# A change to a kernel

A Trainium2 kernel in raw Bass. Each change is traced through the code before it is run; then its result is given, and at the end why.

## The inputs

From the reference program:

~~~python
D_MODEL = 1024
BATCH = 1
SEQ = 512
DEPTH = 2
CONV_DIM = 512
CONV_WIDTH = 3
RET_HEADS = 4
RET_HEAD_DIM = 128
RET_DIM = RET_HEADS * RET_HEAD_DIM
GLA_HEADS = 4
GLA_KEY_HEAD_DIM = 64
GLA_VAL_HEAD_DIM = 128
GLA_KEY_DIM = GLA_HEADS * GLA_KEY_HEAD_DIM
GLA_VAL_DIM = GLA_HEADS * GLA_VAL_HEAD_DIM
GLA_GATE_RANK = 16
GLA_GATE_TAU = 16.0
N_BRANCHES = 3
CHUNK = 64
D_FF = (((8 * D_MODEL + 2) // 3 + 255) // 256) * 256
ROPE_BASE = 10000.0
EPS = 1e-6
IN_COLS = 3 * CONV_DIM + 4 * RET_DIM + 2 * GLA_KEY_DIM + 2 * GLA_VAL_DIM + GLA_GATE_RANK + N_BRANCHES * D_MODEL
DEPTH_2 = 1
HEAD_DIM = 64
D_MIX = D_MODEL
N_HEADS_A = (D_MIX // 2) // HEAD_DIM
N_KV_A = 2
N_HEADS_B = (D_MIX // 2) // HEAD_DIM
DILATED_CONFIGS = ((128, 1), (512, 4), (2048, 16))
Q_BLOCK = 128
GRID_W = 64
ROPE_THETA = 10000.0
D_FF_2 = 2816
NEG_INF = -1e30
A_Q = N_HEADS_A * HEAD_DIM
A_KV = N_KV_A * HEAD_DIM
B_QKV = N_HEADS_B * HEAD_DIM
QKV_COLS = A_Q + 2 * A_KV + 3 * B_QKV
def setup_inputs(seed=0):
    out = dict(first_inputs(seed))
    for name, value in second_inputs(seed + 1).items():
        if name != "x":
            out[name + "_2"] = value
    return out
def setup_inputs(seed=0):
    import zlib
    import numpy as np
    out = dict(_drawn_inputs(seed))
    spreads = {}
    factors = {'ffn1_pre_g_2': 7.795,
     'ffn1_post_g_2': 8.0,
     'mix_pre_g_2': 4.294,
     'mix_post_g_2': 21.3,
     'q_norm_g_2': 8.0,
     'k_norm_g_2': 8.0,
     'ffn2_pre_g_2': 36.863,
     'ffn2_post_g_2': 51.389}
    for name, (base, spread) in spreads.items():
        noise = np.random.default_rng([zlib.crc32(name.encode()), seed]).standard_normal(out[name].shape)
        drawn = base * np.exp(spread * noise) if base else spread * noise
        out[name] = __import__('jax').numpy.asarray(drawn.astype(out[name].dtype))
    for name, factor in factors.items():
        out[name] = (out[name] * factor).astype(out[name].dtype)
    return out
~~~

## The kernel

This version passes the check below. Parts that the changes do not touch are left out, as marked.

~~~python
import math
from contextlib import ExitStack
import numpy as np
import concourse.bass as bass
from concourse import mybir
F32 = mybir.dt.float32
F32R = mybir.dt.float32r
I32 = mybir.dt.int32
U32 = mybir.dt.uint32
ACT = mybir.ActivationFunctionType
ALU = mybir.AluOpType
AX = mybir.AxisListType
CONSTS = 16 * 4
EXP_LN = "natural_log_exp_and_others"
P = 128
T = 512
TT = T // P
D = 1024
KD = D // P
LAYERS = 2
EPS = 1e-6
CONV, RET, GKEY, GVAL, RANK = 512, 512, 256, 512, 16
# ... lines 23 to 26 left out
NEG = -1e30
# ... lines 28 to 36 left out
X_PARTS = 4
LAST = len(LEVELS) - 1
# ... lines 39 to 94 left out
    def __init__(self, sem, per, credit=0):
        self.sem, self.per, self.credit = sem, per, credit
    def upto(self, inst, n):
        return inst * self.per + (self.credit + n)
class Use:
    def __init__(self, mem, drained, filled, n):
        self.mem, self.drained, self.filled, self.n = mem, drained, filled, n
def side_banks():
    layer = [("pre0", 7), ("tm0", 6), ("ga", 4), ("z0", 5), ("z1", 6)]
    layer += [(key, 4 + i % 4) for i, key in enumerate(k for n in range(len(LEVELS)) for k in level_keys(n))]
    layer += [("out0", 7), ("out1", 7), ("out2", 7), ("var0", 6), ("out3", 7), ("var1", 6), ("var2", 6), ("var3", 6)]
    for h in range(HEADS):
        layer += [(f"s{h}0", 4), (f"s{h}1", 5), (f"s{h}2", 6)]
        if h >= 1:
            layer += [(f"out{3 + h}", 7)]
# ... lines 110 to 116 stand in the diff
    second += [("post3a", 7), ("post3b", 7), ("pre4", 7), ("post4a", 7), ("post4b", 7)]
    table, used = {}, [0] * 8
    for key, b in layer:
        table[key] = (b, used[b])
        used[b] += 1
    per = list(used)
    used = [LAYERS * n for n in per]
    for key, b in second:
        table[key] = (b, used[b])
        used[b] += 1
    return table, per
def build(nc, dram):
    ctx = ExitStack()
    with ctx:
        top = [(nc.sbuf_base + 127) // 128 * 128]
        def place(name, shape, dt=F32, offset=None):
            size = 4 * math.prod(shape[1:])
            if offset is None:
                offset = top[0]
                top[0] += (size + 31) // 32 * 32
                assert top[0] <= nc.sbuf_usable_end, name
            return nc.alloc_sbuf_tensor_at(name, shape, dt, offset=offset)
        x = place("x", [P, KD, T])
        u_hi_at = top[0]
        u_hi = place("u_hi", [P, KD, T], F32R)
        u_lo = place("u_lo", [P, KD, T], F32R)
        raw = place("raw", [P, RAW, BLK])
        w_hi = place("w_hi", [P, RING, BLK], F32R)
        w_lo = place("w_lo", [P, RING, BLK], F32R)
        sq_consts = place("sq_consts", [P, N_SQ, P])
        gla_masks = place("gla_masks", [P, len(MASKED), HALF])
        ret_cos = place("ret_cos", [P, T])
        ret_sin = place("ret_sin", [P, T])
        r = place("r", [P, T])
        r_tm = place("r_tm", [P, TT])
        acc = place("acc", [P, T])
        par_all = place("par_all", [P, LAYERS, N_PAR])
# ... lines 154 to 161 stand in the diff
        row_inv = place("row_inv", [P, 4])
        wait_cell = place("wait_cell", [P, 40])
        scratch_at = top[0]
        S = [place(f"scratch{i}", [P, T]) for i in range(5)]
        arena = top[0]
        KB = 1024
        place("arena", [P, 88 * KB // 4])
        def region(name, shape, kb, dt=F32):
            assert kb * KB + 4 * math.prod(shape[1:]) <= 88 * KB, name
            return place(name, shape, dt, arena + int(kb * KB))
        sq_x = region("sq_x", [P, KD, T], 0)
        mix_out = region("mix_out", [P, KD, T], 0)
        ffn_out = place("ffn_out", [P, KD, T], F32, u_hi_at)
        ya_hi = region("ya_hi", [P, 4, T], 0, F32R)
        ya_lo = region("ya_lo", [P, 4, T], 8, F32R)
        ga_w = region("ga_w", [P, KD, P], 16, F32R)
        s_diag = region("s_diag", [P, HEADS, T], 16)
# ... lines 179 to 184 stand in the diff
        g_k = region("g_k", [P, 2, T], 56)
        lev_e = region("lev_e", [P, 2, T], 60)
        lev_q = [region("lev_q0", [P, 2, T], 64), region("lev_q1", [P, 2, T], 44)]
# ... lines 188 to 215 left out
        a_hi = [region("a_q_hi", [P, 4, T], 36, F32R)[:, j, :] for j in range(4)] + [place("a_k_hi", [P, T], F32R, scratch_at)[:, :]]
# ... lines 217 to 222 left out
        bias = region("bias", [P, TT, T], 44)
# ... lines 224 to 231 left out
        ones_c = sq_consts[:, C_ONES, :]
        ident_c = sq_consts[:, C_IDENT, :]
# ... lines 234 to 254 left out
        drained = [sem(f"drained{b}") for b in range(8)]
        filled = [sem(f"filled{b}") for b in range(8)]
        def ev(name, per, credit=0):
            return Event(sem(name), per, credit)
# ... lines 259 to 263 left out
        r_done = ev("r_done", 3)
        out_sq = ev("out_sq", KD + 1)
        t_done = ev("t_done", 2 * (KD - 1))
# ... lines 267 to 274 stand in the diff
        z_exp = ev("z_exp", 2)
        z_ln = ev("z_ln", 2)
        z_log = ev("z_log", 2)
# ... lines 278 to 317 left out
        def side(key, li=None):
            b, n = side_table[key]
            return Use(ps[b], drained[b], filled[b], n if li is None else li * side_per[b] + n)
# ... lines 321 to 325 left out
        def one(i):
            return slice(i, i + 1) if isinstance(i, int) else bass.ds(i, 1)
        def token_half(hf):
            return slice(hf * TH, (hf + 1) * TH)
        def flat(t):
            return t[:, :].rearrange("p (o n) -> p o n", o=1)
# ... lines 332 to 347 left out
        def pe_values(pe, bl, p, ou, e, meanwhile=None):
            for q in range(4):
                s = bl.slot(p + q)
                pe.wait_ge(lo_split, bl.n(p + q) + (RAW + 1))
                for t in range(TT):
# ... lines 353 to 356 left out
                    tok = slice(t * P, (t + 1) * P)
# ... lines 358 to 366 left out
        def pe_values_side(pe, bl, p, meanwhile):
            for q in range(4):
                s = bl.slot(p + q)
                pe.wait_ge(lo_split, bl.n(p + q) + (RAW + 1))
                for t in range(TT):
# ... lines 372 to 376 left out
                    tok = slice(t * P, (t + 1) * P)
# ... lines 378 to 386 left out
        def pe_sums_pre(pe, key, s, li=None):
# ... lines 388 to 390 left out
            nc.tensor.matmul(use.mem[:, :], ones_c, acc[:, :], start=True, stop=True).then_inc(use.filled, 1)
        def pe_sums_half(pe, key, s, hf, paired, li=None):
# ... lines 393 to 428 left out
        def pe_down_end(pe, bl, p, ou, e, key, s, li=None):
            for hf in range(2):
# ... lines 431 to 435 left out
                for q, kn in enumerate(DOWN_K):
# ... lines 437 to 439 left out
                    for k in range(kn):
                        w = slice(k * P, (k + 1) * P)
                        mm = three(to[:, 0:TH], w_hi[:, b, w], w_lo[:, b, w], hid_hi[:, k0 + k, cols], hid_lo[:, k0 + k, cols],
                                   k0 + k == 0, k0 + k == FT - 1)
                        if hf == 1 and k0 + k == 2:
                            pe_sums_half(pe, key, s, 0, False, li)
# ... lines 446 to 450 left out
        def pe_project_end(pe, bl, p, ou, e, in_hi, in_lo, key, s, li=None):
            for hf in range(2):
                to, cols = ps[ou.bank(e + hf)], token_half(hf)
                pe.wait_ge(drained[ou.bank(e + hf)], ou.uses(e + hf) + 1)
                for i in range(2):
# ... lines 456 to 458 left out
                    for k in range(KD):
                        w = slice(k * P, (k + 1) * P)
                        mm = three(to[:, i * TH:(i + 1) * TH], w_hi[:, b, w], w_lo[:, b, w], in_hi[:, k, cols], in_lo[:, k, cols],
                                   k == 0, k == KD - 1)
                        if hf == 1 and i == 0 and k == 2:
                            pe_sums_half(pe, key, s, 0, True, li)
                    if hf == 1:
# ... lines 466 to 477 stand in the diff
            act.wait_ge(block_done, bl.n(p) + 1)
            nc.scalar.activation(w_hi[:, bl.slot(p), :], raw[:, bl.raw(p), :], ACT.Copy).then_inc(hi_split, 1)
        def dve_split(dve, bl, p):
            dve.wait_ge(hi_split, bl.n(p) + 1)
            nc.vector.tensor_tensor(w_lo[:, bl.slot(p), :], raw[:, bl.raw(p), :],
                                    w_hi[:, bl.slot(p), :].bitcast(F32), ALU.subtract).then_inc(lo_split, 1)
        def act_pre(act, s, gains, hf, a=0, b=KD):
            cols = token_half(hf)
            for i in range(a, b):
                k = K_ORDER[i]
                act.wait_ge(x_ready.sem, x_ready.upto(s, hf * KD + i + 1))
                nc.scalar.activation(u_hi[:, k, cols], x[:, k, cols], ACT.Copy, scale=gains[:, k:k + 1]).then_inc(u_hi_ev.sem, 1)
                if hf == 1:
                    nc.scalar.activation(sq_x[:, k, :], x[:, k, :], ACT.Square).then_inc(sq_done.sem, 1)
        def act_first(act, gains, tiles):
            for k in tiles:
                act.wait_ge(x_ready.sem, x_ready.upto(0, k + 1))
                nc.scalar.activation(u_hi[:, k, :], x[:, k, :], ACT.Copy, scale=gains[:, k:k + 1]).then_inc(u_hi_ev.sem, first_inc(k))
        def first_inc(k):
            return 1 if k < KD - 1 else 1 + KD
        def act_rsqrt(act, key, li=None, half=False):
            four = 4.0 if half else 1.0
            use = side(key, li)
            act.wait_ge(use.filled, use.n + 1)
            nc.scalar.activation(r[:, :], use.mem[:, :], ACT.Ln, scale=four / D, bias=four * EPS).then_inc(use.drained, 1)
            src = side(key, li)
            act.wait_ge(src.drained, src.n + 2)
            nc.scalar.activation(r[:, :], r[:, :], ACT.Exp, scale=-0.5).then_inc(r_done.sem, 1)
        def act_rsqrt_half(act, key, hf, li=None, half=False):
            four, cols = 4.0 if half else 1.0, token_half(hf)
            use = side(key + "ab"[hf], li)
            act.wait_ge(use.filled, use.n + 1)
            nc.scalar.activation(r[:, cols], use.mem[:, 0:TH], ACT.Ln, scale=four / D, bias=four * EPS).then_inc(use.drained, 1)
            src = side(key + "ab"[hf], li)
            act.wait_ge(src.drained, src.n + 2)
            nc.scalar.activation(r[:, cols], r[:, cols], ACT.Exp, scale=-0.5).then_inc(r_done.sem, 1)
        def act_join_ffn(act, s, f, bl, ou, key, li, half, gains):
# ... lines 515 to 520 left out
            act_rsqrt_half(act, key, 0, li, half)
# ... lines 522 to 530 left out
            act_rsqrt_half(act, key, 1, li, half)
# ... lines 532 to 534 left out
        def act_join_mix(act, s, bl, p, ou, e, key, li, gains):
# ... lines 536 to 539 left out
            act_rsqrt_half(act, key, 0, li)
# ... lines 541 to 544 left out
            act.wait_ge(acc_done.sem, acc_done.upto(s, 13))
            nc.scalar.activation(sq_m[1][:, :], ps[ou.bank(e + KD - 1)][:, :], ACT.Square).then_inc(out_sq.sem, 1)
            act_pre(act, s + 1, gains, 0, 4, KD)
# ... lines 548 to 560 stand in the diff
            nc.vector.scalar_tensor_tensor(u_lo[:, k, cols], x[:, k, cols], gains[:, k:k + 1],
                                           u_hi[:, k, cols].bitcast(F32), ALU.mult, ALU.subtract).then_inc(u_lo_ev.sem, 1)
        def dve_first(dve, gains, k):
            dve.wait_ge(u_hi_ev.sem, u_hi_ev.upto(0, k + 1))
            nc.vector.scalar_tensor_tensor(u_lo[:, k, :], x[:, k, :], gains[:, k:k + 1],
                                           u_hi[:, k, :].bitcast(F32), ALU.mult, ALU.subtract).then_inc(u_lo_ev.sem, first_inc(k))
        def dve_squares(dve, s, order=K_ORDER):
            for k in range(1, KD):
# ... lines 569 to 571 left out
                nc.vector.tensor_tensor(acc[:, :], sq_x[:, order[0], :] if k == 1 else acc[:, :], sq_x[:, order[k], :],
# ... lines 573 to 578 left out
        def dve_out(dve, s, m, ou, e, gains, out):
            if m >= 2:
# ... lines 581 to 583 left out
                nc.vector.tensor_tensor(acc[:, :], sq_m[0][:, :] if m == 2 else acc[:, :], sq_m[(m - 1) % 2][:, :],
# ... lines 585 to 588 left out
        def dve_last_square(dve, s, n):
            dve.wait_ge(out_sq.sem, out_sq.upto(s, n))
            dve.wait_ge(acc_done.sem, acc_done.upto(s, 7 + n - 2))
            nc.vector.tensor_tensor(acc[:, :], acc[:, :], sq_m[(n - 1) % 2][:, :], ALU.add).then_inc(acc_done.sem, KD - n)
# ... lines 593 to 616 left out
        def dve_join_ffn(dve, s, f, bl, ou, gains, out, next_gains):
# ... lines 618 to 624 left out
            dve.wait_ge(r_done.sem, r_done.upto(s, 2))
            dve_half(dve, s, 0, out, gains, next_gains, {KD - 1: (use.mem[:, 0:TH], use.drained, use.n + 2)},
                     {3: (bl, p + 1), 5: (bl, p + 2)})
            dve.wait_ge(r_done.sem, r_done.upto(s, 3))
# ... lines 629 to 632 left out
        def dve_join_mix(dve, s, bl, p, ou, e, gains, out, next_gains):
# ... lines 634 to 637 left out
            for hf in range(2):
                use = result(ou, e + KD - 2 + hf)
                late = {KD - 2: (use.mem[:, 0:TH], None, 0), KD - 1: (use.mem[:, TH:T], use.drained, use.n + 2)}
                dve.wait_ge(r_done.sem, r_done.upto(s, 2 + hf))
# ... lines 642 to 646 left out
        def pe_ffn(pe, s, f, bl, ou, pre, post, li=None, more=True):
# ... lines 648 to 671 left out
        def act_ffn(act, s, f, bl, ou, pre, post, li=None, half=False, next_gains=None):
            def up(j):
                b, o = turn(bl, ou, j, N_UP, N_UP)
                for i in range(2):
# ... lines 676 to 686 left out
                    nc.scalar.activation(hid_hi[:, one(j * 2 + i), :], flat(f_a[i]), ACT.Copy).then_inc(hid_hi_ev.sem, 1)
# ... lines 688 to 697 left out
        def dve_ffn(dve, s, f, bl, ou, post_gains, next_gains=None):
            def up(j):
                b, o = turn(bl, ou, j, N_UP, N_UP)
                for i in range(2):
                    if not isinstance(j, int) or i > 0:
                        dve_split(dve, b, 2 * i + AHEAD)
                    else:
                        dve_split(dve, b, 1 + AHEAD)
                        dve.wait_ge(r_done.sem, r_done.upto(s, 1))
# ... lines 707 to 718 left out
                    nc.vector.tensor_tensor(hid_lo[:, one(j * 2 + i), :], flat(f_a[i]),
                                            hid_hi[:, one(j * 2 + i), :].bitcast(F32), ALU.subtract).then_inc(hid_lo_ev.sem, 1)
# ... lines 721 to 744 left out
        def tok(i, n=1):
            return slice(i * P, (i + n) * P)
# ... lines 747 to 767 left out
        def _(sp):
            sp.dma_start(par2[:, :], dram["par2"]).then_inc(gains_in, 16)
            def load(bl, p, col, size):
                if isinstance(col, int):
                    src = dram["weights"][:, col:col + size]
                else:
                    src = dram["weights"][:, bass.ds(sp.snap(col), size)]
                sp.wait_ge(lo_split, bl.n(p) + 1)
                sp.dma_start(raw[:, bl.raw(p), 0:size], src).then_inc(raw_in[bl.raw(p)], 16)
# ... lines 777 to 787 left out
            def x_load(i):
                part = slice(i * KD // X_PARTS, (i + 1) * KD // X_PARTS)
                sp.dma_start(x[:, part, :], dram["x"][:, part, :]).then_inc(x_in[i], 16)
# ... lines 791 to 796 left out
            for li in range(LAYERS):
                bl, col = Blocks(li * (N_LAYER // 4)), li * COLS_LAYER
                for i in range(N_HEAD):
                    if li > 0 or i >= 2:
                        load(bl, i, col + i * BLK, BLK)
                    if i == RV + 3:
                        src = side("out3", li)
                        sp.wait_ge(src.drained, src.n + 2)
# ... lines 805 to 819 left out
            for i in range(N_QKV + KD):
                load(bl, i, col + i * BLK, BLK)
                if i == RING:
                    sp.wait_ge(r_done.sem, r_done.upto(4, 3))
                    sp.dma_start(rope_tab[:, :, :], dram["rope_tab"]).then_inc(tables_in, 16)
                if i == N_QKV + AHEAD + RAW - 1:
                    sp.wait_ge(rope_y.sem, 13)
                    sp.dma_start(bias[:, :, :], dram["bias"]).then_inc(bias_in, 16)
# ... lines 828 to 863 left out
        def _(pe):
# ... lines 865 to 903 left out
            def gla_out(h, li):
                if h % 2 == 0:
                    for t in range(TT):
                        pe.wait_ge(drained[layer_outs(li).bank(GV + t)], layer_outs(li).uses(GV + t) + 2)
                    for hh in range(2):
                        src = side(f"gla{LAST}{h + hh}", li)
                        pe.wait_ge(src.drained, src.n + 2)
                use = side(f"out{h}", li)
                pe.wait_ge(use.drained, use.n + 1)
                def add(kt, qt, n, s, first=False, last=False):
                    return nc.tensor.matmul(use.mem[:, tok(qt, n)], g_v[:, kt, tok(h)], s, start=first, stop=last)
                for i in range(TT):
                    add(i, i, 1, s_diag[:, h, tok(i)], i == 0)
# ... lines 917 to 920 left out
            def ret_scores(h, li):
# ... lines 922 to 924 left out
                nc.tensor.matmul(use.mem[:, :], r_k[:, h, tok(0)], r_q[:, h, :], start=True, stop=True).then_inc(use.filled, 1)
                use = side(f"s{h}1", li)
                pe.wait_ge(use.drained, use.n + 1)
                nc.tensor.matmul(use.mem[:, 0:384], r_k[:, h, tok(1)], r_q[:, h, tok(1, 3)], start=True, stop=True)
                nc.tensor.matmul(use.mem[:, 384:512], r_k[:, h, tok(3)], r_q[:, h, tok(3)], start=True, stop=True).then_inc(use.filled, 1)
                use = side(f"s{h}2", li)
                pe.wait_ge(use.drained, use.n + 1)
                nc.tensor.matmul(use.mem[:, 0:256], r_k[:, h, tok(2)], r_q[:, h, tok(2, 2)], start=True, stop=True).then_inc(use.filled, 1)
            def ret_out(h, li):
                for i in range(3):
                    src = side(f"s{h}{i}", li)
                    pe.wait_ge(src.drained, src.n + 2)
# ... lines 937 to 941 left out
                for kt, a, b in ((0, 0, 512), (1, 512, 896), (2, 896, 1152), (3, 1152, 1280)):
                    mm = nc.tensor.matmul(use.mem[:, tok(kt, TT - kt)], r_v[:, kt, tok(h)], s[:, a:b], start=kt == 0, stop=kt == 3)
                mm.then_inc(use.filled, 1)
            def head_var(n, li):
# ... lines 946 to 948 left out
                nc.tensor.matmul(use.mem[:, :], ones_c, sq_h[n % 2][:, :], start=True, stop=True).then_inc(use.filled, 1)
            def layer(li):
                bl, ou, s = Blocks(li * (N_LAYER // 4)), layer_outs(li), li * 2
                def project(i):
                    pe_block(pe, bl, i, ou, i, u_hi, u_lo)
                def sums_k(k):
# ... lines 955 to 961 stand in the diff
                pe.wait_ge(use.drained, use.n + 1)
                for k in range(KD):
# ... lines 964 to 977 stand in the diff
                    if conv_level(i - 1):
                        level(conv_level(i - 1), li)
                project(RQ)
# ... lines 981 to 1022 left out
            for tiles in (range(0, 4), range(4, 6), range(6, 8)):
                for i in range(2):
# ... lines 1025 to 1028 left out
                    for k in tiles:
                        pe.wait_ge(u_lo_ev.sem, u_lo_ev.upto(0, k + 1))
                        w = slice(k * P, (k + 1) * P)
# ... lines 1032 to 1036 left out
            for li in range(LAYERS):
                layer(li)
            bl, ou = Blocks(LAYERS * (N_LAYER // 4)), Outs(LAYERS * (OUT_LAYER // 4))
            pe_ffn(pe, 4, 2, bl, ou, "pre2", "post2")
            bl, ou = bl.on(N_FFN), ou.on(OUT_FFN)
            def q_var(i):
                pe.wait_ge(q_sq.sem, q_sq.upto(0, i + 1))
                use = side(f"qvar{i}")
                pe.wait_ge(use.drained, use.n + 1)
                nc.tensor.matmul(use.mem[:, :], sq_consts[:, C_BD64, :], sq_h[i % 2][:, :], start=True, stop=True).then_inc(use.filled, 1)
# ... lines 1047 to 1053 stand in the diff
                    pe.wait_ge(lo_split, bl.n(5) + (RAW + 1))
                    pe.wait_ge(drained[b], ou.uses(5) + 1)
                    for t in range(TT):
                        for k in range(KD):
                            mm = three(ps[b][:, tok(t)], u_hi[:, k, tok(t)], u_lo[:, k, tok(t)],
                                       w_hi[:, s, tok(k)], w_lo[:, s, tok(k)], k == 0, k == KD - 1)
                    mm.then_inc(block_done, 1)
                else:
# ... lines 1062 to 1067 stand in the diff
                if p == 16:
                    pe.wait_ge(qk_lo.sem, qk_lo.upto(0, 13))
                dense, t, _, it = attention_unit(2 * p)
# ... lines 1071 to 1075 left out
                for n, (q, k) in enumerate(((q_hi, k_hi), (q_lo, k_hi), (q_hi, k_lo))):
                    for h in range(2):
                        rows = head_rows(h)
                        mm = nc.tensor.matmul(ps[ou.bank(E_SCORE + 2 * p + h)][:, :], q[rows, tok(it)], k[rows, :], start=n == 0, stop=n == 2)
# ... lines 1080 to 1084 left out
            def turn_probs(u):
# ... lines 1086 to 1088 left out
                for j in range(TT):
                    mm = nc.tensor.transpose(use.mem[:, tok(j)], prob[:, u % 4, tok(j)], ident_c)
                mm.then_inc(use.filled, 1)
            def weigh(p):
# ... lines 1093 to 1095 left out
                if p == 16:
                    for i in range(TT):
                        src = side(f"dv{i}")
                        pe.wait_ge(src.drained, src.n + 2)
                for h in range(2):
                    src = side(f"pt{2 * p + h}")
                    pe.wait_ge(src.drained, src.n + 2)
# ... lines 1103 to 1105 left out
                for j in range(TT):
                    for h in range(2):
                        v, c = (a_v, HD * h) if dense else (d_v, HD * (2 * t + h))
                        mm = nc.tensor.matmul(use.mem[head_rows(h), tok(it)], v[:, j, c:c + HD], prob_t[:, (2 * p + h) % 4, tok(j)],
# ... lines 1110 to 1131 left out
        def _(act):
            def head_copy(n, li):
# ... lines 1134 to 1138 left out
                nc.scalar.activation(y, use.mem[:, :], ACT.Copy).then_inc(use.drained, 1)
                src = side(f"out{n}", li)
                act.wait_ge(src.drained, src.n + 2)
                nc.scalar.activation(sq_h[n % 2][:, :], y, ACT.Square).then_inc(hn_sq.sem, 1)
            def head_rsqrt(n, li):
# ... lines 1144 to 1147 left out
                nc.scalar.activation(hn_r[:, n % 2, :], use.mem[:, :], ACT.Ln, scale=1.0 / P, bias=EPS).then_inc(use.drained, 1)
                src = side(f"var{n}", li)
                act.wait_ge(src.drained, src.n + 2)
                nc.scalar.activation(hn_r[:, n % 2, :], hn_r[:, n % 2, :], ACT.Exp, scale=-0.5).then_inc(hn_rr.sem, 1)
            def level_exp(n, li):
                act.wait_ge(lev_d.sem, lev_d.upto(li, n))
                nc.scalar.activation(both(lev_e), both(lev_e), ACT.Exp, scale=1.0 / 16).then_inc(lev_x.sem, 1)
            def take_off(n, li):
                for i, key in enumerate(level_keys(n)):
                    use = side(key, li)
                    act.wait_ge(use.filled, use.n + 1)
                    if n == LAST:
                        nc.scalar.activation(s_off[:, i, TH:3 * TH], use.mem[:, :], ACT.Copy).then_inc(use.drained, 1)
                    else:
                        nc.scalar.activation(s_off[:, 2 * i:2 * i + 2, 0:TH], by_head(use.mem), ACT.Copy).then_inc(use.drained, 1)
            def first_tap(i, ou, li):
# ... lines 1164 to 1167 left out
                nc.scalar.activation(c_a[:, :], c_z[:, 0:T], ACT.Copy, scale=par[:, P_CONV + c:P_CONV + c + 1]).then_inc(conv_a.sem, 1)
            def values(bl, p, ou, e, to, li, nth):
                for t in range(TT):
# ... lines 1171 to 1175 left out
                    nc.scalar.activation(to[:, t, :], use.mem[:, :], ACT.Copy, scale=r_tm[:, t:t + 1]).then_inc(use.drained, 1)
# ... lines 1177 to 1179 left out
            def y_high(n, li):
# ... lines 1181 to 1186 left out
                nc.scalar.activation(to[:, n % 4, :], of, ACT.Copy).then_inc(y_hi.sem, 1)
# ... lines 1188 to 1192 left out
                    act.dma_start(rot_s[to:to + HALF, i % 2, :], rot_in[of:of + HALF, i % 2, :]).then_inc(rot_moved[i % 2], 16)
            def layer(li):
                bl, ou, s = Blocks(li * (N_LAYER // 4)), layer_outs(li), li * 2
# ... lines 1196 to 1213 stand in the diff
                    nc.scalar.activation(z_a[t][:, :], z_a[t][:, :], ACT.Exp).then_inc(z_exp.sem, 1)
                for t in range(2):
                    act.wait_ge(z_exp.sem, z_exp.upto(li, t + 1))
                    nc.scalar.activation(z_a[t][:, :], z_a[t][:, :], ACT.Ln, bias=1.0).then_inc(z_ln.sem, 1)
                nc.scalar.activation(both(lev_q[1]), both(lev_q[0]), ACT.Copy).then_inc(zeroed.sem, 1)
                for i in range(12):
                    split(CV + i)
                    if i == 0:
                        act.wait_ge(cum_done.sem, cum_done.upto(li, 2))
                        nc.scalar.activation(both(lev_k[1]), both(lev_k[0]), ACT.Copy).then_inc(zeroed.sem, 1)
# ... lines 1224 to 1267 left out
                with act.Fori(0, GATE_TURNS) as j:
                    b, o = turn(bl.on(N_HEAD), ou.on(N_HEAD), j, N_GATE, N_GATE)
                    for i in range(N_GATE // 2):
# ... lines 1271 to 1274 left out
                        if i % 3 == 2:
# ... lines 1276 to 1278 left out
                            nc.scalar.activation(mg_hi[:, one(j * 2 + m), :], flat(mac[m]), ACT.Copy).then_inc(mg_hi_ev.sem, 1)
# ... lines 1280 to 1296 left out
            for to, name in ((par_all[:, :, :], "par_all"),
                             (sq_consts[:, :, :], "sq_consts"), (wa2_all[:, :, :], "wa2"), (gla_masks[:, :, :], "gla_masks")):
# ... lines 1299 to 1305 left out
            for li in range(LAYERS):
                layer(li)
            bl, ou = Blocks(LAYERS * (N_LAYER // 4)), Outs(LAYERS * (OUT_LAYER // 4))
            act_ffn(act, 4, 2, bl, ou, "pre2", "post2", half=True, next_gains=par2[:, H_MPRE:H_MPRE + KD])
# ... lines 1310 to 1313 left out
            def qk_high(j):
                act.wait_ge(rope_y.sem, rope_y.upto(0, j + 1))
                nc.scalar.activation(rope_parts(j)[0], rope_tile(j)[0], ACT.Copy).then_inc(qk_hi.sem, 1)
            def q_rsqrt(i):
                use = side(f"qvar{i}")
# ... lines 1319 to 1322 left out
                nc.scalar.activation(q_r[:, :], use.mem[:, :], ACT.Ln, scale=n / HD, bias=n * EPS).then_inc(use.drained, 1)
                src = side(f"qvar{i}")
                act.wait_ge(src.drained, src.n + 2)
                nc.scalar.activation(q_r[:, :], q_r[:, :], ACT.Exp, scale=-0.5).then_inc(q_rr.sem, 1)
            for i in range(18):
                if i > 1:
                    act_split(act, bl, i + AHEAD)
# ... lines 1330 to 1340 stand in the diff
                        last = nc.scalar.activation(a_v[:, t, :], use.mem[:, tok(t)], ACT.Copy, scale=r_tm[:, t:t + 1])
                    last.then_inc(use.drained, 1)
                if 1 <= i <= 5:
# ... lines 1344 to 1358 left out
            for t in range(TT):
                use = side(f"dv{t}")
                act.wait_ge(use.filled, use.n + 1)
                nc.scalar.activation(d_v[:, t, :], use.mem[:, :], ACT.Copy, scale=r_tm[:, t:t + 1]).then_inc(use.drained, 1)
            for p in range(33):
                for h in range(2):
                    u = 2 * p + h
                    if p < 32:
# ... lines 1367 to 1373 left out
                        nc.scalar.activation(prob[:, u % 4, :], ps[b][:, :], ACT.Exp, bias=row_max[:, u % 4:u % 4 + 1],
                                             scale=1.0 if p < 16 else -1.0, accum_out=row_sum[:, u % 4:u % 4 + 1]).then_inc(drained[b], 1)
                if p >= 1:
                    for h in range(2):
                        v = 2 * (p - 1) + h
                        if turned_by_act(v):
# ... lines 1380 to 1383 left out
                            nc.scalar.activation(prob_t[:, v % 4, :], use.mem[:, :], ACT.Copy).then_inc(use.drained, 1)
                if p >= 5 and p % 4 == 1 or p == 32:
# ... lines 1386 to 1388 left out
                    nc.scalar.activation(u_hi[:, g, :], use.mem[:, :], ACT.Copy).then_inc(hd_hi.sem, 1)
# ... lines 1390 to 1395 left out
        def _(dve):
            def exponents(n, li):
# ... lines 1398 to 1406 left out
                nc.vector.tensor_tensor(el, mid, cl, ALU.subtract).then_inc(lev_d.sem, 1)
            def decayed(n, li):
# ... lines 1409 to 1420 left out
                else:
                    for h in range(2):
                        rows = head_rows(h)
# ... lines 1424 to 1443 left out
            def y_low(n, li):
                dve.wait_ge(y_hi.sem, y_hi.upto(li, n + 1))
                hi, lo, of = ((ya_hi, ya_lo, c_a[:, :]), (yc_hi, yc_lo, y_c[:, n % 4, :]), (yb_hi, yb_lo, y_b[:, n % 4, :]))[n // 4]
                nc.vector.tensor_tensor(lo[:, n % 4, :], of, hi[:, n % 4, :].bitcast(F32), ALU.subtract).then_inc(y_lo.sem, 1)
            def conv(i, bl, ou, li):
                c, part = i // 3, i % 3
# ... lines 1450 to 1506 left out
                nc.vector.tensor_tensor(s[:, 896:1152], use.mem[:, 0:256], mask[:, 0:256], ALU.mult).then_inc(use.drained, 1)
            def layer(li):
                bl, ou, s = Blocks(li * (N_LAYER // 4)), layer_outs(li), li * 2
# ... lines 1510 to 1520 stand in the diff
                    if i == 0:
                        split(1)
                        dve.wait_ge(r_done.sem, r_done.upto(s, 1))
# ... lines 1524 to 1530 left out
                use = side("ga", li)
                dve.wait_ge(use.filled, use.n + 1)
# ... lines 1533 to 1538 stand in the diff
                    nc.vector.tensor_scalar(z_b[:, t, :], use.mem[:, :], par[:, P_BA + t:P_BA + t + 1], None, ALU.add).then_inc(use.drained, 1)
                for t in range(2):
                    src = side(f"z{t}", li)
                    dve.wait_ge(src.drained, src.n + 2)
                    nc.vector.scalar_tensor_tensor(z_a[t][:, :], z_b[:, t, :], -1.0, z_b[:, t, :], ALU.mult, ALU.min).then_inc(z_abs.sem, 1)
                select(0, li)
                for t in range(2):
                    dve.wait_ge(z_ln.sem, z_ln.upto(li, t + 1))
                    nc.vector.scalar_tensor_tensor(z_b[:, t, :], z_b[:, t, :], 0.0, z_a[t][:, :], ALU.min, ALU.subtract).then_inc(z_log.sem, 1)
                for t in range(2):
                    dve.wait_ge(z_log.sem, z_log.upto(li, t + 1))
                    nc.vector.tensor_tensor_scan(g_cum[:, t, :], ones_c[:, 0:1].to_broadcast([P, T]), z_b[:, t, :], 0.0,
# ... lines 1551 to 1622 left out
                with dve.Fori(0, GATE_TURNS) as j:
                    b, o = turn(bl.on(N_HEAD), ou.on(N_HEAD), j, N_GATE, N_GATE)
                    for i in range(N_GATE // 2):
# ... lines 1626 to 1641 left out
                        if branch == 2:
                            dve.wait_ge(mg_hi_ev.sem, mg_hi_ev.upto(li, j * 2 + (m + 1)))
                            nc.vector.tensor_tensor(mg_lo[:, one(j * 2 + m), :], flat(mac[m]),
                                                    mg_hi[:, one(j * 2 + m), :].bitcast(F32), ALU.subtract).then_inc(mg_lo_ev.sem, 1)
# ... lines 1646 to 1710 left out
            def qk_low(j):
                hi, lo = rope_parts(j)
                dve.wait_ge(qk_hi.sem, qk_hi.upto(0, j + 1))
                nc.vector.tensor_tensor(lo, rope_tile(j)[0], hi.bitcast(F32), ALU.subtract).then_inc(qk_lo.sem, 1)
            for i in range(18):
                if i > 1:
                    dve_split(dve, bl, i + AHEAD)
                if i == 0:
                    dve_split(dve, bl, 1 + AHEAD)
                    dve.wait_ge(r_done.sem, r_done.upto(5, 1))
# ... lines 1721 to 1760 left out
            def head_low(g):
                use = side(f"o{g}")
                dve.wait_ge(hd_hi.sem, hd_hi.upto(0, g + 1))
                nc.vector.tensor_tensor(u_lo[:, g, :], use.mem[:, :], u_hi[:, g, :].bitcast(F32), ALU.subtract).then_inc(use.drained, 1)
# ... lines 1765 to 1800 left out
    for li in range(LAYERS):
# ... lines 1802 to 1825 left out
    return np.concatenate(out, axis=1)
# ... lines 1827 to 1830 left out
    for li in range(LAYERS):
# ... lines 1832 to 1836 left out
        out.append(np.concatenate(cols, axis=1))
    return np.stack(out, axis=1)
def second_gains(a):
    cols = [per_partition(a["norm_mix_pre"][0])]
    cols += [per_partition(a[n + "_2"][0]) for n in ("ffn1_post_g", "mix_pre_g", "mix_post_g", "ffn2_pre_g", "ffn2_post_g")]
    cols += [np.concatenate([a[n + "_2"][0][AXIAL]] * 2).reshape(P, 1) for n in ("q_norm_g", "k_norm_g")]
    return np.concatenate(cols, axis=1)
def constants():
    f = np.float32
    i, j = np.arange(P)[None, :], np.arange(P)[:, None]
    squares = [np.ones((P, P), f), np.eye(P, dtype=f), (i // HD == j // HD).astype(f)]
    masks = []
    for lev in MASKED:
        mask = (i // lev == j // lev) & (j % lev < lev // 2)
        masks.append(mask[:, np.arange(P) % lev >= lev // 2].astype(f))
    c = np.arange(T)[None, :] - np.arange(P)[:, None]
    log_g = np.log(1.0 - 2.0 ** (-5.0 - np.arange(HEADS)))
    decay = [np.where(c >= 0, np.exp(lg * np.maximum(c, 0)), 0.0).astype(f) for lg in log_g]
    inv = np.power(f(10000.0), -np.arange(HD, dtype=f) / f(HD)).astype(f)
    t = np.arange(T)
    def angles(pos, dim):
        freqs = np.power(f(10000.0), -np.arange(0, dim, 2, dtype=f) / f(dim)).astype(f)
        return pos.astype(f)[:, None] * freqs[None, :]
    row, col, seq = angles(t // 64, HD // 2), angles(t % 64, HD // 2), angles(t, HD)
    axial = np.concatenate([row, col] * 4, axis=1).T
    along = np.concatenate([seq, seq] * 2, axis=1).T
    sign = np.where(np.arange(P) % HD < HD // 2, -1, 1).astype(f)[:, None]
    tables = [g.astype(f) for x in (axial, along) for g in (np.cos(x), sign * np.sin(x))]
    d = t[None, :] - t[:, None]
    times = sum(((d % dil == 0) & (np.abs(d // dil) <= win // 2 // dil)).astype(int) for win, dil in ((128, 1), (512, 4), (2048, 16)))
    bias = np.where(times > 0, np.log(np.maximum(times, 1)), NEG).astype(f)
    return {
        "sq_consts": np.stack(squares, axis=1), "gla_masks": np.stack(masks, axis=1), "ret_mask": np.stack(decay, axis=1),
        "inv_freq": np.concatenate([-inv, inv]).reshape(P, 1), "rope_tab": np.stack(tables, axis=1),
        "bias": bias.reshape(TT, P, T).transpose(1, 0, 2),
    }
def kernel(**inputs):
    import concourse.bacc as bacc
    from concourse.bass_utils import run_bass_kernel_spmd
    a = {k: np.asarray(v) for k, v in inputs.items()}
    arrays = {
        "x": a["x"][0].T.reshape(KD, P, T).transpose(1, 0, 2),
        "positions": a["positions"].reshape(1, T),
# ... lines 1880 to 1886 stand in the diff
    nc = bacc.Bacc("TRN2", target_bir_lowering=False, num_devices=1)
    dram = {k: nc.dram_tensor(f"in_{k}", v.shape, mybir.dt.from_np(v.dtype), kind="ExternalInput").ap() for k, v in arrays.items()}
    dram["out"] = nc.dram_tensor("out", (P, KD, T), F32, kind="ExternalOutput").ap()
# ... lines 1890 to 1892 left out
    return y.transpose(2, 1, 0).reshape(1, T, D)
~~~

## The check

Each version is built for the chip and then run in the instruction-level simulator with its race detector on. The run must end, and the outputs must be finite and agree with the reference within bounds. A version can fail by a data race, a semaphore race, a deadlock, NaN or inf, wrong values, a read of memory that it has not written, or a refusal by the build. The simulator fills memory that was never written with NaN and refuses most reads of bytes that still belong to an earlier tile. The race detector takes semaphore waits and drains, with what follows from them, as order. Queue order serves between TensorE's matmuls and transposes, except in the row-tile case below; on another engine it does not order a compute instruction's write after an earlier compute instruction's read, whatever the distance. It also counts as data races, when nothing orders them, two engines on one PSUM bank and 32-partition quadrant, reads included; two matmuls from different row tiles of one tiling mode into one bank and quadrant; and two Pool instructions in which different Q7 cores both read or both write the same 16 partitions, the cores being counted from each operand's start partition. A wait on an engine's compute instruction covers its earlier compute instructions. Most reads of SBUF or PSUM bytes last written under another tensor's name are refused, padding included.

## Change 1, to the kernel above

~~~diff
--- before.py
+++ after.py
@@ -110,7 +110,7 @@
         if h >= 2:
             layer += [(f"var{2 + h}", 6)]
     layer += [("out7", 7), ("var6", 6), ("var7", 6), ("post0a", 7), ("post0b", 7), ("pre1", 7), ("post1a", 7), ("post1b", 7)]
-    second = [("pre2", 7), ("post2a", 7), ("post2b", 7), ("pre3", 7), ("tm3", 6)]
+    second = [("pre2", 7), ("post2a", 7), ("post2b", 7), ("pre3", 7), ("tm3", 4)]
     second += [(f"qvar{i}", 6) for i in range(5)]
     second += [(f"dv{t}", 4 + t) for t in range(TT)]
     second += [(f"pt{u}", 4 + u % 2) for u in range(64)] + [(f"o{g}", 6 + g % 2) for g in range(KD)]
@@ -154,8 +154,8 @@
         par = place("par", [P, N_PAR])
         par2 = place("par2", [P, N_PAR2])
         inv_freq = place("inv_freq", [P, 1])
-        wa2_all = place("wa2_all", [2 * RANK, LAYERS, GKEY])
-        wa2 = place("wa2", [2 * RANK, GKEY])
+        wa2_all = place("wa2_all", [6 * RANK, LAYERS, GKEY])
+        wa_s = place("wa_s", [6 * RANK, GKEY], F32R)
         v_sum = place("v_sum", [P, TT, HEADS])
         row_max = place("row_max", [P, 4])
         row_sum = place("row_sum", [P, 4])
@@ -179,6 +179,7 @@
         s_off = region("s_off", [P, HEADS, 768], 24)
         g_v = region("g_v", [P, TT, GVAL], 36)
         ga_t = region("ga_t", [2 * RANK, T], 44)
+        ga_s = region("ga_s", [6 * RANK, T], 46, F32R)
         hn_r = region("hn_r", [P, 2, T], 44)
         g_cum = region("g_cum", [P, 2, T], 48)
         g_q = region("g_q", [P, 2, T], 52)
@@ -267,8 +268,10 @@
         half_done = ev("half_done", 1)
         late_out = ev("late_out", 1)
         values_out = ev("values_out", 2 * (TT - 1))
-        r_tm_done = ev("r_tm_done", 1)
-        par_done = ev("par_done", 2)
+        par_done = ev("par_done", 1)
+        wa_split = ev("wa_split", 2)
+        ga_hi = ev("ga_hi", 2)
+        ga_lo = ev("ga_lo", 1)
         zeroed = ev("zeroed", 6)
         ga_split = ev("ga_split", 2)
         z_abs = ev("z_abs", 2)
@@ -466,12 +469,12 @@
                         mm.then_inc(block_done, 1)
                 if hf == 0:
                     mm.then_inc(half_done.sem, 1)
-        def pe_sums_tm(pe, key, li=None):
+        def pe_turn_r(pe, key, s, li=None):
             use = side(key, li)
             pe.wait_ge(use.drained, use.n + 1)
+            pe.wait_ge(r_done.sem, r_done.upto(s, 1))
             for t in range(TT):
-                mm = nc.tensor.matmul(use.mem[:, 2 * t:2 * t + 2], acc[:, t * P:(t + 1) * P], ones_c[:, 0:2],
-                                      start=True, stop=True)
+                mm = nc.tensor.transpose(use.mem[:, t * P:(t + 1) * P], r[:, t * P:(t + 1) * P], ident_c)
             mm.then_inc(use.filled, 1)
         def act_split(act, bl, p):
             act.wait_ge(raw_in[bl.raw(p)], bl.raw_uses(p) * 16 + 16)
@@ -548,13 +551,12 @@
             act_rsqrt_half(act, key, 1, li)
             act_split(act, bl, p + KD + 3)
             act_pre(act, s + 1, gains, 1)
-        def act_rsqrt_tm(act, key, li=None):
+        def act_r_tm(act, key, li=None):
             use = side(key, li)
             act.wait_ge(use.filled, use.n + 1)
-            nc.scalar.activation(r_tm[:, :], use.mem[:, 0:2 * TT:2], ACT.Ln, scale=1.0 / D, bias=EPS).then_inc(use.drained, 1)
+            nc.scalar.activation(r_tm[:, :], use.mem[:, 0:T:P], ACT.Copy).then_inc(use.drained, 1)
             src = side(key, li)
             act.wait_ge(src.drained, src.n + 2)
-            nc.scalar.activation(r_tm[:, :], r_tm[:, :], ACT.Exp, scale=-0.5).then_inc(r_tm_done.sem, 1)
         def dve_low(dve, s, gains, hf, i):
             cols, k = token_half(hf), K_ORDER[i]
             dve.wait_ge(u_hi_ev.sem, u_hi_ev.upto(s, hf * KD + i + 1))
@@ -955,7 +957,6 @@
                     if k == 6:
                         pe.wait_ge(consts_in, CONSTS)
                         pe_sums_pre(pe, "pre0", s, li)
-                        pe_sums_tm(pe, "tm0", li)
                 pe_block(pe, bl, 3, ou, 3, u_hi, u_lo, each_k=sums_k)
                 pe.wait_ge(ga_split.sem, ga_split.upto(li, 2))
                 use = side("ga", li)
@@ -964,14 +965,14 @@
                     nc.tensor.matmul(use.mem[:, :], ga_w[:, k, :], u_hi[:, k, :], start=k == 0, stop=False)
                     mm = nc.tensor.matmul(use.mem[:, :], ga_w[:, k, :], u_lo[:, k, :], start=False, stop=k == KD - 1)
                 mm.then_inc(use.filled, 1)
+                pe_turn_r(pe, "tm0", s, li)
                 pe_values(pe, bl, GV, ou, GV)
-                src = side("ga", li)
-                pe.wait_ge(src.drained, src.n + 2)
-                pe.wait_ge(par_done.sem, par_done.upto(li, 2))
+                pe.wait_ge(wa_split.sem, wa_split.upto(li, 2))
+                pe.wait_ge(ga_lo.sem, ga_lo.upto(li, 1))
                 for t in range(2):
                     use = side(f"z{t}", li)
                     pe.wait_ge(use.drained, use.n + 1)
-                    nc.tensor.matmul(use.mem[:, :], wa2[:, tok(t)], ga_t[:, :], start=True, stop=True).then_inc(use.filled, 1)
+                    nc.tensor.matmul(use.mem[:, :], wa_s[:, tok(t)], ga_s[:, :], start=True, stop=True).then_inc(use.filled, 1)
                 level(0, li)
                 for i in range(12):
                     project(CV + i)
@@ -1047,7 +1048,6 @@
             def sums_k(k):
                 if k == 6:
                     pe_sums_pre(pe, "pre3", 5)
-                    pe_sums_tm(pe, "tm3")
             for i in range(3, 14):
                 if i == 5:
                     b, s = ou.bank(5), bl.slot(5)
@@ -1062,6 +1062,8 @@
                     pe_block(pe, bl, i, ou, i, u_hi, u_lo, each_k=sums_k if i == 3 else None)
                 if 3 <= i <= 7:
                     q_var(i - 3)
+                if i == 3:
+                    pe_turn_r(pe, "tm3", 5)
             def score(p):
                 if p == 0:
                     pe.wait_ge(qk_lo.sem, qk_lo.upto(0, 5))
@@ -1196,18 +1198,24 @@
                 def split(i):
                     act_split(act, bl, i + AHEAD)
                 nc.scalar.preload_act_table_set(EXP_LN)
-                act.wait_ge(par_done.sem, par_done.upto(li, 2))
+                act.wait_ge(par_done.sem, par_done.upto(li, 1))
                 act.wait_ge(zeroed.sem, zeroed.upto(li, 4))
                 nc.scalar.activation(ga_w[:, :, 0:RANK], par[:, P_WGA:].rearrange("p (k n) -> p k n", k=KD),
                                      ACT.Copy).then_inc(ga_split.sem, 1)
+                nc.scalar.activation(flat(wa_s), wa2_all[:, one(li), :], ACT.Copy).then_inc(wa_split.sem, 1)
                 split(1)
                 act_rsqrt(act, "pre0", li)
-                act_rsqrt_tm(act, "tm0", li)
                 act.wait_ge(r_done.sem, r_done.upto(s, 1))
                 nc.scalar.activation(r_r[:, :], r[:, :], ACT.Square).then_inc(r_squared.sem, 1)
                 for i in range(2, 8):
                     split(i)
-                act.wait_ge(r_tm_done.sem, r_tm_done.upto(li, 1))
+                    if i == 6:
+                        src = side("ga", li)
+                        act.wait_ge(src.drained, src.n + 2)
+                        for part in (0, 2):
+                            rows = slice(part * 2 * RANK, (part + 1) * 2 * RANK)
+                            nc.scalar.activation(ga_s[rows, :], ga_t[:, :], ACT.Copy).then_inc(ga_hi.sem, 1)
+                act_r_tm(act, "tm0", li)
                 values(bl, GV, ou, GV, g_v, li, 0)
                 for t in range(2):
                     act.wait_ge(z_abs.sem, z_abs.upto(li, t + 1))
@@ -1330,11 +1338,10 @@
                 if i == 0:
                     act_split(act, bl, 1 + AHEAD)
                     act_rsqrt(act, "pre3")
-                    act_rsqrt_tm(act, "tm3")
                 if i <= 4:
                     q_square(i)
                 if i == 5:
-                    act.wait_ge(r_tm_done.sem, r_tm_done.upto(LAYERS, 1))
+                    act_r_tm(act, "tm3")
                     use = result(ou, 5)
                     act.wait_ge(block_done, bl.n(5) + (RING + 1))
                     for t in range(TT):
@@ -1510,11 +1517,13 @@
                 def split(i):
                     dve_split(dve, bl, i + AHEAD)
                 nc.vector.tensor_copy(flat(par), par_all[:, one(li), :]).then_inc(par_done.sem, 1)
-                nc.vector.tensor_copy(flat(wa2), wa2_all[:, one(li), :]).then_inc(par_done.sem, 1)
-                dve.wait_ge(par_done.sem, par_done.upto(li, 2))
+                dve.wait_ge(par_done.sem, par_done.upto(li, 1))
                 dve.wait_ge(ga_split.sem, ga_split.upto(li, 1))
                 nc.vector.tensor_tensor(ga_w[:, :, RANK:2 * RANK], par[:, P_WGA:].rearrange("p (k n) -> p k n", k=KD),
                                         ga_w[:, :, 0:RANK].bitcast(F32), ALU.subtract).then_inc(ga_split.sem, 1)
+                low = slice(4 * RANK, 6 * RANK)
+                dve.wait_ge(wa_split.sem, wa_split.upto(li, 1))
+                nc.vector.tensor_tensor(flat(wa_s)[low], wa2_all[low, one(li), :], flat(wa_s)[low].bitcast(F32), ALU.subtract).then_inc(wa_split.sem, 1)
                 for i in range(4):
                     if i > 1:
                         split(i)
@@ -1533,6 +1542,10 @@
                 nc.vector.tensor_tensor(ga_t[:, :], use.mem[0:2 * RANK, :], r[0:2 * RANK, :], ALU.mult).then_inc(use.drained, 1)
                 for i in range(5, 8):
                     split(i)
+                    if i == 6:
+                        dve.wait_ge(ga_hi.sem, ga_hi.upto(li, 2))
+                        nc.vector.tensor_tensor(ga_s[2 * RANK:4 * RANK, :], ga_t[:, :], ga_s[0:2 * RANK, :].bitcast(F32),
+                                                ALU.subtract).then_inc(ga_lo.sem, 1)
                 for t in range(2):
                     use = side(f"z{t}", li)
                     dve.wait_ge(use.filled, use.n + 1)
@@ -1880,7 +1893,7 @@
         "weights": weight_stream(a),
         "par_all": layer_parameters(a),
         "par2": second_gains(a),
-        "wa2": np.concatenate([a["gla_w_a2"].transpose(1, 0, 2)] * 2),
+        "wa2": np.concatenate([a["gla_w_a2"].transpose(1, 0, 2)] * 6),
     }
     arrays.update(constants())
     arrays = {k: np.ascontiguousarray(v) for k, v in arrays.items()}
~~~

### Trace

**1. The diff, hunk by hunk.**
- `side_banks`: `tm3` moves from bank 6 to bank 4, so the use counts of both banks shift in `second`.
- Placement: `wa2_all` goes from 32 to 96 rows. `wa2` is replaced by `wa_s` (96 rows, F32R).
- Arena: new `ga_s`, [96, 512] F32R at 46 KiB.
- Events: `r_tm_done` goes, `par_done` drops to 1 per layer, and `wa_split` 2, `ga_hi` 2, `ga_lo` 1 arrive.
- `pe_sums_tm` becomes `pe_turn_r`: four transposes of `r`.
- `act_rsqrt_tm` becomes `act_r_tm`: one strided Copy.
- PE layer: the turn follows the ga matmuls, and the z matmuls read `wa_s` and `ga_s`.
- PE second part: the turn of `tm3` comes after block 3 and `q_var(0)`.
- ACT: writes `wa_s`, writes the two high parts of `ga_s` at i == 6, and calls `act_r_tm` later.
- DVE: writes the low rows of `wa_s`, and `ga_lo` at i == 6.
- Host: `wa2` is repeated six times.

**2. Space and shapes.** Per partition, `wa2_all` still takes 2*256*4 = 2048 bytes and `wa_s` takes the 1024 of `wa2`, so there is no growth. `ga_s` takes 2048 bytes, 46 to 48 KiB, inside the arena. On the host, `transpose(1, 0, 2)` gives (16, 2, 256), and six copies give (96, 2, 256), matching `wa2_all`.

**3. Is the transposed r the right value?** `pre0` is `ones_c` against `acc`, so every row of `r` holds the same per-token value, with scale 1/D and bias EPS (`half` is False for `pre0` and `pre3`). Transposing `r[:, 128t:128t+128]` puts token 128t+p on partition p in each column of block t. `use.mem[:, 0:T:P]` picks columns 0, 128, 256, 384, shape [P, 4], which is `r_tm`'s shape. The old code applied the same Ln and Exp to the same sums. The four outputs fill one 2 KiB bank on disjoint columns. The Trainium skill's PSUM page says transposes packed into one bank are fine, since nothing accumulates. Values agree.

**4. Ordering around the turn.** PE waits `r_done.upto(s, 1)`, first raised by the Exp in `act_rsqrt`. `ident_c` lies in `sq_consts`, covered by the `consts_in` wait at k == 6. ACT, the engine that later rewrites `r`, waits `use.filled` of `tm0` before its Copy, so the PE read is over before any later `r` write. The readers of `r_tm` in `values` follow `act.wait_ge(src.drained, src.n + 2)`, met by the Copy itself. `r_tm_done` had one waiter at each of two sites and both are replaced. For layer 1, the old reads of `r_tm` raised `drained`, on which later PE bank reuse waited, and ACT now waits on later PE work. Closed.

**5. Bank 6 in the layer.** The order in the table is `tm0`, then `z1`. PE issues the turn, then the values, then z0 and z1. z1 waits for `drained` at its n+1, raised by `act_r_tm`, which ACT runs after split(7) and needs only `tm0` filled. No cycle.

**6. Bank 4 in the second part.** Could `tm3` and `qvar0` swap? PE runs block 3, `q_var(0)`, then the turn. In bank 6 with `tm3` listed first, `q_var(0)` would wait for a drain not yet possible; the move avoids that. In bank 4 the order is `tm3`, `dv0`, `pt0`. ACT drains `tm3` at i == 5 and PE fills it after block 3. `q_var(0)` needs `q_square(0)`, which ACT issues at i == 0. `tm3` holds index 2*per[4], the count after both layers. The counts close.

**7. The z product.** `ga_t` rows 0:32 multiply duplicated `wa2` rows. `part` takes 0 and 2, so ACT writes `ga_s` rows 0:32 and 64:96 with the high part. DVE writes rows 32:64 with `ga_t` minus `ga_s[0:32]`. `wa_s` rows 0:64 stay high and rows 64:96 become the residual. The sum over 96 rows is high*high, high*low of ga, low of w*high of ga. Only low*low is missing, as in the other three-term products. All 96 rows of each operand are written under their own names before the matmul.

**8. Legality of the partition placement.** `low` is 64:96; `wa2_all[low]` and `wa_s[low]` both start at 64. In `ga_lo` the inputs `ga_t` and `ga_s[0:2 * RANK]` both start at 0, and only the output starts at 32. The Trainium skill's VectorE page asks that two SBUF inputs start in one quadrant; an output elsewhere only holds the instruction. Both inputs comply. The ACT Copy from rows 0:32 to 64:96 has one input and a 32-aligned start. Both matmul operands are F32R. The in-place low part of `wa_s` reads and writes the same elements.

**9. Waits for wa_s.** ACT reads `wa2_all` after `par_done`, raised by DVE. The DVE wait on the constants is left out; the printed old code read `par_all` and `wa2_all` in adjacent DVE lines, so the wait stood before the first and covered both loads. DVE waits `wa_split.upto(li, 1)`: in layer 0 that is 1, in layer 1 it is 3. Only ACT's increment can bring it there, since DVE's own comes after the wait. PE waits 2 and 4. In layer 1, ACT's rewrite comes long after the z results of layer 0 were consumed (`z_abs` waits). Closed.

**10. Waits for ga_s and a possible cycle.** PE: ga matmuls, turn, values, wait `ga_lo`. DVE: the multiply raises `drained` of `ga`, then split(5), split(6), wait `ga_hi` 2, write `ga_lo`. ACT: split(6), wait `ga` drained n+2, two Copies, split(7). DVE's split(6) needs only ACT's split(6), issued before ACT's wait. ACT's wait needs DVE's multiply, which precedes split(5). The ga matmuls precede the values on PE. No engine waits for something behind its own partner's wait. The removed PE wait on `ga` drained is implied by `ga_lo`, which follows `ga_hi`, which follows that drain.

**11. Who else owns 46 to 48 KiB?** `hn_r`, `lev_q[1]` and `bias` overlap, and some regions are left out. Could a `z_a` or `z_b` buffer lie there, written after z0 while z1 still reads `ga_s`? ACT writes all of `lev_q[1]` (44 to 48) right after the `z_ln` instructions without waiting for `z_log`, while DVE still has to read both `z_b` and `z_a`. The passing code could not do that if they lay there. The write of `lev_q[1]` itself follows `z_abs.upto(li, 2)`, hence z1 filled, hence the last reads of `ga_s` and `ga_t`. It covers all 128 partitions, so no stale-name bytes remain for its readers. On entry, ACT's first `ga_s` write follows `ga` drained, and so the ga matmuls and the PE work of the previous layer before them. Closed for the printed code.

**12. par_done.** Its one remaining increment per layer matches `upto(li, 1)` in ACT and DVE; the PE wait is gone along with `wa2`.

**13. Weighing.** No fault was found. The riskiest new access is the `ga_s` buffer between `ga_t` and `g_cum`. It closes on `act.wait_ge(z_abs.sem, z_abs.upto(li, t + 1))` before `lev_q[1]` is written, and on `pe.wait_ge(ga_lo.sem, ...)` before it is read. Left-out regions and preamble waits leave a small risk. The forecast is that the version passes.

Verdict before the run: it passes the check (chance of passing: 87 in 100).

### Result

The version passed the check. It also gave the right result on a Trainium2 chip.

## Why change 1 passed

A near version failed with a data race:

~~~text
RaceCondition: Single-core race (core 0)
READ(ga_s_89) without proper synchronization with prior op WRITE(ga_s_89) which is Activation instruction #41, but this READ is only synchronized with Activation instructions through #40.
Prior Instruction I-11336 : ACT Activation out=[dt.float32r@ga_s_89_set+32768:[[512, 32], [1, 512]]] in=[dt.float32@ga_t_88_set:[[512, 32], [1, 512]], 0, 1, 0] func=ActivationFunctionType.Copy  update:S[ga_hi]++1
[cut]
~~~

From that version to this one:

~~~diff
--- before.py
+++ after.py
@@ -111,6 +111,6 @@
             layer += [(f"var{2 + h}", 6)]
     layer += [("out7", 7), ("var6", 6), ("var7", 6), ("post0a", 7), ("post0b", 7), ("pre1", 7), ("post1a", 7), ("post1b", 7)]
-    second = [("pre2", 7), ("post2a", 7), ("post2b", 7), ("pre3", 7), ("qvar0", 6), ("tm3", 6)]
-    second += [(f"qvar{i}", 6) for i in range(1, 5)]
+    second = [("pre2", 7), ("post2a", 7), ("post2b", 7), ("pre3", 7), ("tm3", 4)]
+    second += [(f"qvar{i}", 6) for i in range(5)]
     second += [(f"dv{t}", 4 + t) for t in range(TT)]
     second += [(f"pt{u}", 4 + u % 2) for u in range(64)] + [(f"o{g}", 6 + g % 2) for g in range(KD)]
@@ -1544,5 +1544,5 @@
                     split(i)
                     if i == 6:
-                        dve.wait_ge(ga_hi.sem, ga_hi.upto(li, 1))
+                        dve.wait_ge(ga_hi.sem, ga_hi.upto(li, 2))
                         nc.vector.tensor_tensor(ga_s[2 * RANK:4 * RANK, :], ga_t[:, :], ga_s[0:2 * RANK, :].bitcast(F32),
                                                 ALU.subtract).then_inc(ga_lo.sem, 1)
~~~

The easiest place to break is the hand-off of `ga_s` to the z matmuls. ACT writes rows 0:32 and then 64:96, each Copy raising `ga_hi` by one. DVE writes rows 32:64 and raises `ga_lo`. The PE then reads all 96 rows in both z matmuls. For the first, z0, the only printed wait that covers both ACT writes goes through DVE: `pe.wait_ge(ga_lo.sem, ga_lo.upto(li, 1))`. The second, z1, also waits for bank 6 to be drained by `act_r_tm`, which ACT runs after both Copies. Of ACT's writes, the `ga_lo` wait covers only what DVE itself had waited for.

DVE needs only rows 0:32 for its own subtraction, so one increment would do for it. The line `dve.wait_ge(ga_hi.sem, ga_hi.upto(li, 2))` waits for both Copies, so `ga_lo` carries both on to the PE. The targets are 2 in layer 0 and 4 in layer 1.

The near version used `upto(li, 1)`. Its message names the unprotected write: Activation #41, an ACT Copy to `ga_s_89` at +32768 = 64 * 512, thus row 64 on, 32 rows. The reader was ordered only through #40, likely the first Copy. The message does not name the reader; likely it is the z0 matmul, since the DVE reads only rows 0:32 of `ga_s` and z1 has the wait on bank 6. The other hunk, which moves `tm3`, touches no access to `ga_s`.

The check's text gives the rule: waits "with what follows from them" are order, and a wait on an engine's compute instruction covers its earlier compute instructions, not a later one.

The trace in hindsight. The forecast was right. Step 10 decided it: it reads "wait `ga_hi` 2, write `ga_lo`" and follows that chain to the PE. It used the chain for deadlock and for the removed `ga` wait, though, and did not say that the count 2, not 1, is what orders the Copy of rows 64:96 before the z0 matmul. Step 7 has those rows written before the matmul without naming the wait. Step 13 names the right buffer but only the `ga_lo` half of the chain.

Step 9 rested on a left-out DVE wait for the constants, and step 11 on unseen regions. The result settles both doubts for the simulator check; the chip run showed a right result.

To carry over. When one engine's semaphore stands in for another engine's writes, check that the middle engine waits for every write the final reader needs, not only for those it reads itself, above all when a buffer is filled in several parts.
